# A change to a kernel

A Trainium2 kernel in raw Bass. Each change is traced through the code before it is run; then its result is given, and at the end why.

## The inputs

From the reference program:

~~~python
D_MODEL = 1024
BATCH = 1
SEQ = 1024
DEPTH = 2
DEC_BATCH = 8
DEC_SEQ = 1
PAST_LEN = 1024
PAGE_SIZE = 128
N_A_LAYERS = DEPTH // 2
N_B_LAYERS = DEPTH - N_A_LAYERS
D_RNN = D_MODEL
LRU_HEADS = 8
LRU_BLOCK = D_RNN // LRU_HEADS
LRU_CONV_W = 4
LRU_C = 8.0
N_HEADS = 16
HEAD_DIM = 64
N_KV_HEADS = 4
GROUP = N_HEADS // N_KV_HEADS
Q_WIDTH = N_HEADS * HEAD_DIM
L_CMP = 32
D_CMP = 16
CMP_HIDDEN = 128
L_SEL = 64
TOP_N = 8
WINDOW = 512
Q_BLOCK = 128
ROT_DIM = HEAD_DIM // 4
ROPE_THETA = 500000.0
N_KV_SLOTS = 4
D_FF = 3 * D_MODEL
FFN_CONV_W = 3
N_MOD = 6
EPS = 1e-6
NEG_INF = -1e30
FORCED_SCORE = 1e6
kernel_name = 'hawk_nsa_yoco_decode_step'
~~~

The reference program's inputs, by name, type and shape:

~~~text
x_prompt: float32 [1, 1024, 1024]
x_sample: float32 [8, 1, 1024]
c_prompt: float32 [1, 1024]
c_sample: float32 [8, 1024]
cache_nsa_kv: float32 [80, 128, 4, 4, 64]
page_table: int32 [8, 8]
state_nsa_win: float32 [8, 512, 2, 4, 64]
state_lru_h: float32 [1, 8, 1024]
state_lru_conv: float32 [1, 8, 3, 1024]
state_ffn_conv: float32 [2, 8, 2, 6144]
w_mod: float32 [2, 1024, 6144]
b_mod: float32 [2, 6144]
g_norm: float32 [2, 4, 1024]
w_lru_in: float32 [1, 1024, 2048]
b_lru_in: float32 [1, 2048]
w_lru_conv: float32 [1, 4, 1024]
b_lru_conv: float32 [1, 1024]
w_lru_gate: float32 [1, 2, 8, 128, 128]
b_lru_gate: float32 [1, 2, 1024]
lru_lambda: float32 [1, 1024]
w_lru_out: float32 [1, 1024, 1024]
g_kv: float32 [1024]
w_mod_kv: float32 [1024, 2048]
b_mod_kv: float32 [2048]
w_kv: float32 [1024, 1536]
pe_cmp: float32 [2, 32, 64]
w_cmp1: float32 [2, 2048, 128]
b_cmp1: float32 [2, 128]
w_cmp2: float32 [2, 128, 64]
w_nsa_qg: float32 [1, 1024, 1072]
w_nsa_out: float32 [1, 1024, 1024]
w_ffn_in: float32 [2, 1024, 6144]
w_ffn_conv: float32 [2, 3, 6144]
b_ffn_conv: float32 [2, 6144]
w_ffn_out: float32 [2, 3072, 1024]
~~~

## The kernel

This version passes the check below. Parts that the changes do not touch are left out, as marked.

~~~python
import numpy as np
import concourse.bass as bass
from concourse import mybir
F32 = mybir.dt.float32
F32R = mybir.dt.float32r
I32 = mybir.dt.int32
ALU = mybir.AluOpType
ACT = mybir.ActivationFunctionType
AXX = mybir.AxisListType.X
ds = bass.ds
P = 128
D = 1024
KT = D // P
NPR = 1024
NS = 8
TOK = NPR + NS
NCH = 3
CH = TOK // NCH
# ... lines 19 to 32 left out
PAGES = 8
# ... lines 34 to 48 left out
T_Q = T_KV + 12
T_O = T_Q + 9
T_FFN1 = T_O + 8
# ... lines 52 to 64 left out
def build(nc, a, o):
# ... lines 66 to 78 left out
    w_raw = [sb(f"w_raw{i}", [P, 1024]) for i in range(2)]
# ... lines 80 to 84 left out
    ident = sb("ident", [P, P])
# ... lines 86 to 92 left out
    deps, zero, one = misc[:, 0:1], misc[:, 1:2], misc[:, 2:3]
# ... lines 94 to 97 left out
    v_new = sb("v_new", [NS, 2, 256])
# ... lines 99 to 107 left out
    def view(name, region, shape, dt=F32, at_byte=0):
        assert at_byte + 4 * int(np.prod(shape[1:])) <= REG * 5
        return sb(name, shape, dt, offset=reg[region] + at_byte)
    def pack(names, region):
        out, off = {}, 0
        for n, shape, dt in names:
            out[n] = view(n, region, shape, dt, off)
# ... lines 115 to 117 left out
    X = view("X", 4, [P, KT, TOK])
    HA = [view("hA_hi", 1, [P, KT, TOK], F32R), view("hA_lo", 2, [P, KT, TOK], F32R)]
    SS = [view("s_hi", 0, [P, KT, TOK], F32R), view("s_lo", 3, [P, KT, TOK], F32R)]
    HB = [view("hB_hi", 2, [P, KT, WIDE], F32R), view("hB_lo", 3, [P, KT, WIDE], F32R)]
    OS = [view("o_lo", 2, [P, KT, TOK], F32R), view("o_hi", 3, [P, KT, TOK], F32R)]
    XQ = view("xq", 4, [P, KT * TOK + 16])
    QR = XQ[:, 0:KT * TOK].rearrange("p (k t) -> p k t", t=TOK)
    Y = view("gelu_y", 3, [P, KT, TOK])
    O1 = view("O1", 1, [P, KT, TOK])
    O0 = view("O0", 0, [P, KT, TOK])
    G = [view("g_hi", 1, [P, PAIRS, TOK], F32R), view("g_lo", 1, [P, PAIRS, TOK], F32R, REG // 2)]
    mw = [view(f"mw{i}", 1 + i // 2, [P, 4, 1024], F32, i % 2 * 16384) for i in range(4)]
    mrow = view("mrow", 3, [P, 4, 512])
    cT = view("cT", 3, [P, KT * NC], F32, 8192)
    def norm_bufs(region):
        return pack([(f"{n}_{region}", [P, TOK], F32) for n in ("sq0", "sq1", "t0", "t1", "h0", "h1")], region)
    NB = {r: norm_bufs(r) for r in (0, 1, 2)}
    WX = [(view(f"wx_hi{r}", r, [P, 1024], F32R, 16640), view(f"wx_lo{r}", r, [P, 1024], F32R, 20736)) for r in range(2)]
# ... lines 136 to 138 left out
    L = pack([("lu", [P, TOK + 3], F32), ("uc", [P, TOK], F32), ("hs", [P, TOK], F32), ("tr", [P, TOK], F32),
# ... lines 140 to 142 left out
    def kvbuf(name, shape, dt, off):
        return view(name, 0, shape, dt, off)
# ... lines 145 to 168 left out
    C = pack([("w1k", [P, 16, P], F32), ("w1v", [P, 16, P], F32), ("w2", [P, 2, 64], F32), ("pe", [P, 2, 16], F32),
              ("hid", [P, 2, 4, 64], F32), ("kc", [P, 2, 2, 64], F32), ("vc", [P, 2, P], F32),
              ("cadd", [P, QT, 64], F32), ("cmul", [P, QT, 64], F32), ("m1", [P, QT, 16], F32), ("m2", [P, QT, 16], F32),
              ("im0", [P, 2, 64], F32), ("im", [P, 2, 16], F32), ("top", [P, 2, 8], F32), ("im2", [P, 2, 16], F32),
              ("cm", [P, 8], F32), ("cs", [P, 8], F32), ("ct", [P, 4, P], F32)], 3)
    C["b1c"] = misc[:, 6:8]
    qpk, qsw = view("qpk", 3, [P, 2, TOK]), view("qsw", 3, [P, 2, TOK], F32, 8 * TOK)
    OC = view("oc", 2, [P, KT, TOK])
    vall = view("vall", 0, [P, NS, PAGES, 256])
    sbuf_s = [view(f"pages{i}", 3 + i, [P, PAGES, 768]) for i in range(2)]
    skw = [view(f"kwin{i}", 3 + i, [P, 2, 512], F32, 24576) for i in range(2)]
    vwin = view("vwin", 3, [P, NS, 4, 256])
# ... lines 181 to 186 stand in the diff
        off = start
        out = []
        for n, shape, dt in items:
            out.append(sb(n, shape, dt, offset=off))
            off += (4 * int(np.prod(shape[1:])) + 31) // 32 * 32
        assert off <= limit, (off, limit)
        return out
    (sw1k, sw2, sE, kcs, s_c, s_hm, s_smp, sg48, sgate, snm, ssum, sim_, stop_, sim2, ssel, pnew, ptab) = run_of(
        spots["rms"], spots["rms"] + 3 * 4128,
        [("sw1k", [P, 16, P], F32), ("sw2", [P, 2, 64], F32), ("sE", [NS, P], F32), ("kcs", [P, 2, 63], F32), ("s_c", [P, 64], F32),
         ("s_hm", [P, 16], F32), ("s_smp", [P, NS], F32), ("sg48", [P, 3, 16], F32), ("sgate", [P, 3], F32), ("snm", [P, 3], F32),
         ("ssum", [P, 3], F32), ("sim_", [P, 17], F32), ("stop_", [P, 8], F32), ("sim2", [P, 17], F32), ("ssel", [P, 17], F32),
         ("pnew", [P, 2, NS], F32), ("ptab", [1, NS * PAGES], I32)])
    aw0 = wbase
    vcs, qp0, qp1 = run_of(aw0 + 3776, aw0 + 16384, [("vcs", [P, NS, 256], F32), ("qpad0", [P, NS, 2, 32], F32),
# ... lines 202 to 205 left out
    s_w = sb("s_w", [P, 513], offset=aw0 + 3776 + 2 * 8192)
    PA = nc.alloc_psum_tensor("PA", [P, NCH, 512], F32).ap()
    PB = nc.alloc_psum_tensor("PB", [P, NCH, 512], F32).ap()
    PC = nc.alloc_psum_tensor("PC", [P, 512], F32).ap()
    PD = nc.alloc_psum_tensor("PD", [P, 512], F32).ap()
    PS = [PA, PB]
    S = {}
    def sem(n):
        if n not in S:
            S[n] = nc.alloc_semaphore(n)
        return S[n]
# ... lines 217 to 226 left out
    def rows_of(pe, landed, bank, cs=csil, tiles=mt, loaded="mt_in"):
        pe.wait_ge(sem(loaded), landed)
        for k in range(KT):
            q = 32 * (k % 4)
            mm = pe.matmul(bank[q:q + 32, 0:2 * P].rearrange("p (e n) -> p e n", n=P), cs[:, NC * k:NC * k + 32],
# ... lines 232 to 238 left out
    def ffn_mod(pe, c, p):
        n = c * PAIRS + (p + 12)
        pe.wait_ge(sem("md_ev"), n)
        rows_of(pe, n * 16 + 16, PC)
# ... lines 243 to 247 left out
        fold_of(pe, n, PD[:, 2 * q * NC:2 * (q + 1) * NC])
    def row_out(act, p, bank, rows=mr):
        act.wait_ge(sem("md_rows"), p + 1)
        after(act, sem("md_fold"), p)
        act.activation(rows, bank[:, 0:2 * P].rearrange("p (e n) -> p e n", n=P), ACT.Copy).then_inc(sem("md_ev"), 1)
    def add_bias(dve, d0, n, src, folded):
        t = d0 + FIRST
        dst = modT[:, t:t + n, :] if isinstance(d0, int) else modT[:, ds(t, n), :]
# ... lines 256 to 265 left out
    def mod_load(sp, p, tiles=mt):
        after(sp, sem("md_rows"), p)
        t = p * 2 + FIRST
        src = a["mw"][t:t + 2] if isinstance(p, int) else a["mw"][ds(t, 2)]
        sp.dma_start(tiles, src.rearrange("t p n -> p t n")).then_inc(sem("mt_in"), 16)
# ... lines 271 to 293 left out
    def square(act, n, k, src):
# ... lines 295 to 297 left out
        act.activation(c3(out) if src.ndim == 3 else out, src, ACT.Square).then_inc(sem("nsq_ready"), 1)
# ... lines 299 to 303 left out
    def warm(pe, bank, products):
        for _ in range(products):
            pe.matmul(bank[:, 0:P], ident, ident, start=True, stop=True, skip_group_check=True)
# ... lines 307 to 328 left out
    FFN_EV = {0: 24, 1: 72 + 12 + 9 + 8}
    FFN_DONE = {0: 24, 1: 149}
    def ffn_vec(l, name, k, f):
        return v(name, f + (l * 144 + k * 48 if name == "w_ffn_conv" else l * 48))
    def ffn_act(act, l):
        E0, D0, t0 = FFN_EV[l], FFN_DONE[l], (T_FFN0, T_FFN1)[l]
        act.wait_ge(sem("x_spill"), (64, 192)[l])
        def pair(c, p, mod):
            n = c * PAIRS + (p + FT * l)
            for b, u in enumerate(("ua", "ub")):
                if p == 0:
                    act.wait_ge(sem("tile_done"), c * 16 + (D0 + b + 1) - 8 * (0 if isinstance(c, int) and c == 0 else 1))
                else:
                    act.wait_ge(sem("tile_done"), c * 16 + (D0 + 2 * p + b + 1))
                after(act, sem("conv_done"), n * 2 - (1 - b))
                act.activation(c3(F[u][:, 2:2 + WIDE]), PS[(D0 + b) % 2][:, :, 0:CW], ACT.Copy).then_inc(sem("ev_act"), 1)
# ... lines 345 to 351 left out
    def ffn_dve(dve, l):
        t0 = (T_FFN0, T_FFN1)[l]
# ... lines 354 to 395 left out
        def gated(c, p, n):
# ... lines 397 to 402 left out
            dve.tensor_tensor(G[1][:, p, :], F["g32"], G[0][:, p, :].bitcast(F32), ALU.subtract).then_inc(sem("g_ready"), 1)
        def sums_out(c, first):
            for n in range(KT):
                dve.wait_ge(sem("tile_done"), c * 16 + (D0 + 10 + n + 1 if not (first == "last") else D0 + 8 + n + 1))
                ps = PS[(D0 + n) % 2][:, :, 0:CH]
                dst = c3(O0[:, n, :])
                if first is True:
                    dve.tensor_copy(dst, ps).then_inc(sem("ev_dve"), 1)
                else:
                    dve.tensor_tensor(dst, dst, ps, ALU.add).then_inc(sem("ev_dve"), 1)
# ... lines 413 to 436 left out
    def ffn_pe(pe, tile, norm_tiles, l):
        t0 = (T_FFN0, T_FFN1)[l]
# ... lines 439 to 446 left out
        def up(c, p, w, ws=None):
            for b in range(2):
                pe.wait_ge(sem("w_split"), w + b + 1)
# ... lines 450 to 454 left out
        def down(c, w, last_chunk=False):
            if last_chunk:
                pe.wait_ge(sem("w_split"), w + 1)
                for ks in ((0, 1, 2), (3,)):
                    pe.wait_ge(sem("g_ready"), c * PAIRS + (ks[-1] + 1 + FT * l))
                    for b in range(2):
# ... lines 461 to 464 left out
                        if ks[-1] == 3:
                            mm.then_inc(sem("tile_done"), 1)
            else:
                pe.wait_ge(sem("g_ready"), c * PAIRS + (PAIRS + FT * l))
            for d in range(1 if last_chunk else 0, 4):
                pe.wait_ge(sem("w_split"), w + d + 1)
# ... lines 471 to 505 left out
        use, at_use = {}, 0
# ... lines 507 to 513 left out
    def kv_act(act):
# ... lines 515 to 520 left out
        for n in range(12):
# ... lines 522 to 525 left out
            act.wait_ge(sem("tile_done"), KV_DONE + n + 1)
# ... lines 527 to 529 left out
            act.activation(c3(kb[n % 2]), PS[n % 2][:, :, 0:CW], ACT.Copy).then_inc(sem("ev_act"), 1)
# ... lines 531 to 540 left out
    def kv_pe(pe, tile, norm_tiles, first_tiles):
# ... lines 542 to 558 left out
        for n in range(2, 12):
            pe.wait_ge(sem("w_split"), T_KV + n + 1)
# ... lines 561 to 571 left out
    def kv_dve(dve):
# ... lines 573 to 584 left out
        def used(n):
            kind, t = n // 2, n % 2
            if kind < 2:
                for half in range(2):
                    for par in range(2):
                        src = kb[n % 2][half * 64:half * 64 + 64, 0:NPR].rearrange("p (n m two) -> p m n two", m=8, two=2)
                        cp = dve.tensor_copy(K2[kind][par * 64:par * 64 + 64, :, 2 * t + half, :], src[:, :, :, par])
                cp.then_inc(sem("kb_used"), 1)
            elif n in ROT:
# ... lines 594 to 597 left out
                for c in range(3):
                    u = USE[n] + c
                    dve.wait_ge(sem("aux_done"), u + 1)
                    cs = slice(c * CH, (c + 1) * CH)
                    dve.tensor_tensor(kx[:, cs], PCD[u % 2][:, 0:CH], sinT[:, cs], ALU.mult).then_inc(sem("aux_used"), 1)
# ... lines 603 to 608 left out
            else:
# ... lines 610 to 617 left out
                dve.tensor_copy(v_new[0:NS, b, t * P:(t + 1) * P], PCD[u % 2][0:NS, 0:P]).then_inc(sem("aux_used"), 1)
# ... lines 619 to 628 left out
        dve.wait_ge(sem("tile_done"), KV_DONE + 12)
# ... lines 630 to 642 left out
    def edge_lo(dve, shift):
        dve.tensor_tensor(HB[1][:, :, NPR:TOK], ts, HB[0][:, :, NPR:TOK].bitcast(F32), ALU.subtract)
        dve.tensor_copy(HB[1][:, :, WIDE - 3:WIDE], mrows(shift)[:, :, 0:3])
        dve.tensor_tensor(HB[1][:, :, TOK:TOK + NC], mrows(shift), HB[0][:, :, TOK:TOK + NC].bitcast(F32),
                          ALU.subtract).then_inc(sem("edge_lo"), 1)
        dve.drain()
    def lo_row(dve, hn, scale, k):
        dve.wait_ge(sem("hi_done"), 8 * hn + k + 1)
        dve.scalar_tensor_tensor(HB[1][:, k, 0:NPR], X[:, k, 0:NPR], mcol(scale, k), HB[0][:, k, 0:NPR].bitcast(F32),
                                 ALU.mult, ALU.subtract).then_inc(sem("h_ready"), 1)
# ... lines 653 to 663 left out
    def q_hi(act, first, last):
        for k in range(first, last):
            if k < KT - 1:
                act.wait_ge(sem("hb_free"), k + 1)
            else:
                act.wait_ge(sem("tile_done"), KV_DONE + 12)
            hi_row(act, 7, k)
    def norm_act(act, n, x_done, scale):
# ... lines 672 to 681 left out
        act.activation(rms[:, NPR:TOK], PD[:, 0:NS], ACT.Sqrt, bias=deps).then_inc(sem("sqrt_done"), 1)
        act.wait_ge(sem("rms_spread2"), n // 2)
        act.activation(rms[:, 0:512], PC, ACT.Copy)
        act.activation(rms[:, 512:1024], PD, ACT.Copy).then_inc(sem("rms_out"), 1)
    Q_EV, Q_DONE = 84, 132
    def q_pe(pe, tile):
        for n in range(2, 9):
            pe.wait_ge(sem("w_split"), T_Q + n + 1)
# ... lines 690 to 695 left out
        pe.transpose(PD[0:NS, 0:48], rms[0:48, NPR:TOK], ident[0:48, 0:48]).then_inc(sem("gt_done"), 1)
    def q_rows(n):
        return XQ[:, n * TOK:n * TOK + WIDE] if n < 8 else kx
    def q_act(act):
        act.wait_ge(sem("x_spill"), 128)
        for n in range(9):
            act.wait_ge(sem("tile_done"), Q_DONE + n + 1)
            after(act, sem("q_scaled"), n)
            act.activation(c3(q_rows(n)), PS[n % 2][:, :, 0:CW], ACT.Copy).then_inc(sem("ev_act"), 1)
        act.wait_ge(sem("q_scaled"), 9)
        act.activation(rms, kx[:, 0:TOK], ACT.Tanh, scale=0.5).then_inc(sem("gate_tanh"), 1)
    def q_dve(dve):
# ... lines 708 to 718 left out
        dve.tensor_scalar(gsmp, PD[0:NS, 0:48], 0.5, 0.5, ALU.mult, ALU.add).then_inc(sem("gates_ready"), 1)
# ... lines 720 to 733 left out
    def stage_c_pe(pe):
# ... lines 735 to 741 left out
        compress_pe(pe, lambda kv, m: K2[kv][:, m, :, :], [PA[:, 0, :], PA[:, 1, :]]).then_inc(sem("hid_done"), 1)
        pe.wait_ge(sem("hid_ready"), 1)
        for half in range(2):
            pe.matmul(PB[64 * half:64 * half + 64, 0, 0:126], C["w2"][:, 0, :],
                      C["hid"][:, 0, half:4:2, 0:63], start=True, stop=True)
        for half in range(2):
# ... lines 748 to 784 left out
    def stage_c_act(act):
# ... lines 786 to 795 left out
        for u in range(16):
# ... lines 797 to 802 left out
            act.activation(flat(C["ct"]), PB[:, u % 2, :], ACT.Copy).then_inc(sem("ct_ready"), 1)
            act.wait_ge(sem("oc_mm"), u + 1)
            act.activation(OC[:, t * 4:t * 4 + 4, i * P:(i + 1) * P], PCD[u % 2].rearrange("p (r n) -> p r n", n=P),
                           ACT.Copy).then_inc(sem("oc_done"), 1)
# ... lines 807 to 820 left out
    def stage_c_dve(dve):
# ... lines 822 to 824 left out
        dve.tensor_tensor(C["b1c"], PD[:, 0:2], vec[:, VC["b_cmp1"]:VC["b_cmp1"] + 2], ALU.add).then_inc(sem("b1_ready"), 1)
        dve.drain()
        dve.wait_ge(sem("kc_done"), 1)
        for half in range(2):
            hs = slice(64 * half, 64 * half + 64)
            vs = slice(64 * half, 64 * half + 63)
            dve.tensor_copy(C["kc"][hs, :, half, 0:63], PB[hs, 0, 0:126].rearrange("p (t n) -> p t n", n=63))
            cp = dve.tensor_copy(C["vc"][vs, :, 64 * half:64 * half + 64], PB[vs, 1, 0:128].rearrange("p (t n) -> p t n", n=64))
        cp.then_inc(sem("kc_ready"), 1)
# ... lines 834 to 837 left out
        def shifted(u):
# ... lines 839 to 848 left out
            dve.tensor_tensor(s3, ps, bn(C["cm"], i), ALU.subtract).then_inc(sem("cs_ready"), 1)
# ... lines 850 to 852 left out
        for u in range(16):
# ... lines 854 to 862 left out
            dve.tensor_reduce(C["cs"], s3, AXX, ALU.add)
            dve.drain()
            if i == 0:
                dve.tensor_scalar(C["cs"], C["cs"], 1e-30, None, ALU.max)
# ... lines 867 to 869 left out
            dve.tensor_tensor(s3, s3, bn(C["cs"], i), ALU.mult).then_inc(sem("pc_done"), 1)
# ... lines 871 to 911 left out
    def pack_in(sp):
        sp.wait_ge(sem("kb_rotated"), 4)
        for dst, src in ((cosT, a["cos_packed"]), (sinT, a["sin_packed"])):
            sp.dma_start(dst, src).then_inc(sem("qpk_in"), 16)
        sp.wait_ge(sem("kc_done"), 1)
        sp.wait_ge(sem("qpk_out"), 16 * 6)
        for i, dst in enumerate((qpk, qsw)):
            sp.dma_start(dst, q_dram[i].rearrange("(t p) c -> p t c", p=P)).then_inc(sem("qpk_in"), 16)
# ... lines 920 to 966 left out
    def att_pe(pe):
# ... lines 968 to 972 left out
        def scores(g):
            r, t, i = BLOCKS[GROUPS[g][0]]
            after(pe, sem("max_done"), 2 * (g - 1))
            for b, k, x, n, w in runs(g, False):
                for half in range(2):
                    hs = slice(64 * half, 64 * half + 64)
# ... lines 979 to 1020 left out
    def att_act(act):
        def copy_out(g):
# ... lines 1023 to 1025 left out
            act.activation(to, of, ACT.Copy).then_inc(sem("pt0_ready"), 1)
            if g % 2:
                act.wait_ge(sem("t1_done"), g + 1)
                to, of = half_rows(g, 1)
                act.activation(to, of, ACT.Copy).then_inc(sem("pt_odd_ready"), 1)
# ... lines 1031 to 1044 left out
    def att_dve(dve):
        def maxima(g):
# ... lines 1047 to 1049 left out
            for half in range(2):
# ... lines 1051 to 1054 left out
                for b, k, x, n, w in runs(g, True):
                    ps, pb = PS[half][:, g % 2, n * P:(n + w) * P], ring[half][:, x * P:(x + w) * P]
                    nm = nmx[:, (2 * j + b) % 16, half:half + 1]
                    first = 3e38 if k == branch_tiles(i, b)[0] else nm
# ... lines 1059 to 1072 left out
        def add(j):
            r, t, i = BLOCKS[j]
            dve.wait_ge(sem("pv_done"), LAST_GROUP[j] + 1)
            dst = OC[:, r + 4 * t, i * P:(i + 1) * P]
            dve.tensor_tensor(dst, dst, PS[j % 2][:, 2, 0:P], ALU.add).then_inc(sem("oc_added"), 1)
# ... lines 1078 to 1089 left out
    def stage_c_pool(pool):
        for u in range(16):
# ... lines 1092 to 1099 left out
            pool.tensor_tensor(blocks(pb[:, 512:1024], i), blocks(pb[:, 0:512], i),
                               gtok[:, i, t * 8:t * 8 + 8].unsqueeze(2).broadcast_to([P, 8, seen(i)]), ALU.mult).then_inc(sem("pg_ready"), 1)
    def att_pool(pool):
        for u in range(NU):
# ... lines 1104 to 1107 left out
            pool.tensor_tensor(pmark, zero[0:1], zero[0:1], ALU.add)
# ... lines 1109 to 1116 left out
    FILL = (PAGES + 1) * 16
# ... lines 1118 to 1123 left out
    def smp_pe(pe):
# ... lines 1125 to 1129 left out
        def key_rows():
            pe.wait_ge(sem("qpad_ready"), 2)
            for q in range(0, NS, 2):
                for b in range(2):
                    for s in (q, q + 1):
                        new_rows(pe, s, 1, rows(PA[:, 2, :], b, 1, s), lambda t: k_new[:, b, t, s:s + 1])
        for s in range(NS + 1):
            if s < NS:
# ... lines 1138 to 1141 left out
                out = [PB[:, 1 + kv, 0:260].rearrange("p (g c) -> p g c", c=65) for kv in range(2)]
                for kv in range(2):
                    for m in range(16):
                        rhs = big[:, :, kv * 256 + (m % 8) * 32:kv * 256 + (m % 8) * 32 + 32].rearrange("p j (g b) -> p j g b", b=8)
                        dst = out[kv][:, :, 1:65] if m < 8 else out[kv][:, :, 0:64]
                        mm = pe.matmul(dst.rearrange("p g (j b) -> p j g b", b=8), (sw1k if kv == 0 else sw1v)[:, m, :],
# ... lines 1148 to 1151 left out
            if s >= 1:
# ... lines 1153 to 1155 left out
                for half in range(2):
                    pe.matmul(PC[64 * half:64 * half + 64, 0:126], sw2[:, 0, :], shid[:, 0, half:4:2, 0:63], start=True,
                              stop=True, skip_group_check=True)
                for g in range(4):
                    mm = pe.matmul(PD[0:63, g * 64:(g + 1) * 64], shid[:, 1, g, 0:63], sw2[:, 1, :], start=True, stop=True,
                                   skip_group_check=True)
                mm.then_inc(sem("skc_done"), 1)
            if s < NS:
                for c in range(2):
                    new_rows(pe, s, 1, rows(PA[:, c, :], 0, 512, s), lambda t: big[:, 4 * c:4 * c + 4, 512 + t * P:512 + (t + 1) * P])
                new_rows(pe, s, 1, rows(PB[:, 0, :], 0, 512, s), lambda t: skw[s % 2][:, t, :]).then_inc(sem("page_used"), 1)
            if s >= 1:
                pe.wait_ge(sem("skc_ready"), s)
                mm = new_rows(pe, s - 1, 0, rows(PA[:, 2, :], 64, 63, s - 1), lambda t: kcs[:, t, :])
        mm.then_inc(sem("ss_done"), 1)
        pe.matmul(PD[:, 256:304], sE, gsmp, start=True, stop=True, skip_group_check=True).then_inc(sem("sgate_mm"), 1)
        pe.wait_ge(sem("pc_ready"), 1)
        pe.matmul(PC[:, 0:64], perm, s_c, start=True, stop=True).then_inc(sem("simp_mm"), 1)
        pe.wait_ge(sem("sp_ready"), 1)
        pe.transpose(PD[0:64, 0:P], s_c, ident).then_inc(sem("sT_done"), 1)
# ... lines 1176 to 1210 stand in the diff
            if s:
                act.wait_ge(sem("skc_done"), s)
            for kv in range(2):
                gl = act.activation(shid[:, kv, :, 0:63], hidden(PB[:, 1 + kv, :]), ACT.Gelu_apprx_tanh,
# ... lines 1215 to 1226 stand in the diff
            act.activation(OS[1][:, k, :], OC[:, k, :], ACT.Copy).then_inc(sem("o_hi"), 1)
    def smp_dve(dve):
        for b in range(2):
            dve.memset(flat(qpad[b]), 0.0)
        dve.drain()
        for b, src in enumerate((ts, QR[:, :, NPR:TOK])):
            for par in range(2):
                for t in range(2):
                    for half in range(2):
                        hs = slice(64 * half, 64 * half + 64)
                        c0 = 16 * par + 8 * t + 4 * half
                        cp = dve.tensor_copy(qpad[b][hs, par:NS:2, t, c0:c0 + 4],
                                             src[hs, 4 * t:4 * t + 4, par:NS:2].rearrange("p r s -> p s r"))
            cp.then_inc(sem("qpad_ready"), 1)
        for s in range(NS):
            dve.wait_ge(sem("skc_done"), s + 1)
            dve.tensor_copy(kcs, PC[:, 0:126].rearrange("p (t n) -> p t n", n=63))
            dve.tensor_copy(vcs[0:63, s, :], PD[0:63, 0:256]).then_inc(sem("skc_ready"), 1)
# ... lines 1245 to 1257 left out
        dve.tensor_copy(s_c[:, 0:63], PA[:, 2, 64:127])
        shifted(0, s_c, 63)
        dve.tensor_copy(s_w[:, 1:512], PB[:, 0, 1:512])
        dve.memset(s_w[:, 0:1], NEG)
        dve.tensor_copy(s_w[:, 512:513], PA[:, 2, 1:2])
        shifted(1, s_w, 513)
        dve.wait_ge(sem("sgate_mm"), 1)
        for b in range(3):
            dve.tensor_tensor(sg48[:, b, :], PD[:, 256 + b * 16:272 + b * 16], s_hm, ALU.mult)
# ... lines 1267 to 1271 left out
        dve.tensor_scalar(s_c[:, 0:63], s_c[:, 0:63], sgate[:, 0:1], None, ALU.mult).then_inc(sem("sp_ready"), 1)
        q4 = PC[:, 0:64].rearrange("p (j q) -> p j q", q=4)
# ... lines 1274 to 1278 left out
        dve.memset(sim_[:, 15:17], FORCED)
        normalised(1, s_w, 513, sgate[:, 2:3])
        dve.drain()
        dve.tensor_scalar(pnew[:, 1, :], s_smp, s_w[:, 512:513], None, ALU.mult).then_inc(sem("sp_ready"), 1)
        select_blocks(dve, sim_.unsqueeze(1), ssel.unsqueeze(1), stop_.unsqueeze(1), sim2.unsqueeze(1), 1)
        dve.drain()
        dve.tensor_tensor(s_s[:, 0:1024].rearrange("p (j k) -> p j k", k=64), PA[:, 0:2, :].rearrange("p c (j k) -> p (c j) k", k=64),
                          ssel[:, 0:16].unsqueeze(2).broadcast_to([P, 16, 64]), ALU.add)
        dve.tensor_copy(s_s[:, 1024:1025], PA[:, 2, 0:1])
        shifted(2, s_s, 1025)
        normalised(2, s_s, 1025, sgate[:, 1:2])
# ... lines 1290 to 1313 stand in the diff
            dve.tensor_tensor(OS[0][:, k, :], OC[:, k, :], OS[1][:, k, :].bitcast(F32), ALU.subtract).then_inc(sem("o_ready"), 1)
        dve.drain()
    def smp_sp(sp):
        sp.wait_ge(sem("sel_ready"), 16)
        sp.wait_ge(sem("oc_done"), 16)
        sp.wait_ge(sem("q_back"), 16 * 4)
        sp.dma_start(ptab, a["page_table"]).then_inc(sem("ptab_in"), 16)
        for dst, n in ((sw1k, "w1k"), (sw1v, "w1v"), (sw2, "w2"), (perm, "rowsum"), (sE, "rows"), (s_hm, "head_of_row"), (s_smp, "sample_of_row")):
            sp.dma_start(flat(dst), a[n]).then_inc(sem("smp_in"), 16)
        sp.wait_ge(sem("ptab_in"), 16)
        def pages(s, src, dst, name):
            for j in range(PAGES):
                page = sp.value_load(ptab[0:1, s * PAGES + j:s * PAGES + j + 1], min_val=0, max_val=NPHYS - 1)
                sp.dma_start(dst(j), a[src][ds(page, 1)].rearrange("o p n -> (o p) n")).then_inc(sem(name), 16)
        for s in range(NS):
# ... lines 1329 to 1331 left out
            if s >= 2:
                sp.wait_ge(sem("page_used"), s - 1)
            pages(s, "pages", lambda j: sbuf_s[s % 2][:, j, :], f"page_in{s % 2}")
            sp.dma_start(flat(skw[s % 2]), a["kwin"][s]).then_inc(sem(f"page_in{s % 2}"), 16)
            if s >= 1:
                pages(s - 1, "pages_v", lambda j: vall[:, s - 1, j, :], "vall_in")
        pages(NS - 1, "pages_v", lambda j: vall[:, NS - 1, j, :], "vall_in")
        sp.wait_ge(sem("page_used"), NS - 1)
        for s in range(NS):
            sp.dma_start(vwin[:, s, :, :].rearrange("p k n -> p (k n)"), a["vwin"][s]).then_inc(sem("vwin_in"), 16)
    @block.sync
    def _(sp):
        for dst, src in ((cT, a["cT"]), (vec, a["vec"]), (fold, a["fold"]), (ident, a["ident"])):
            sp.dma_start(dst, src).then_inc(sem("const_in"), 16)
# ... lines 1346 to 1350 left out
        def tile_load(t, b):
            after(sp, sem("w_split"), t - 1)
            src = a["w"][t] if isinstance(t, int) else a["w"][ds(t, 1)].rearrange("o p n -> (o p) n")
            sp.dma_start(w_raw[b], src).then_inc(sem(f"w_in{b}"), 16)
        def stream(t0, t1):
            n = (t1 - t0) // 2
            if n:
                rolled(sp, 0, n, lambda i: [tile_load(i * 2 + t0 + c, (t0 + c) % 2) for c in range(2)])
            if (t1 - t0) % 2:
                tile_load(t1 - 1, (t1 - 1) % 2)
        tile_load(0, 0)
        tile_load(1, 1)
# ... lines 1363 to 1367 left out
        def gate_weights(j):
            after(sp, sem("gate_mm"), j * 3)
            src = a["gw"][j] if isinstance(j, int) else a["gw"][ds(j, 1)].rearrange("o p n -> (o p) n")
            sp.dma_start(L["gw"], src).then_inc(sem("gw_in"), 16)
        gate_weights(0)
        tile_load(2, 0)
        tile_load(3, 1)
        with sp.Fori(1, KT) as j:
            tile_load(j * 2 + 2, 0)
            tile_load(j * 2 + 3, 1)
# ... lines 1378 to 1380 left out
        for n in range(KT):
            if n + 2 < KT:
                tile_load(T_LRUO + n + 2, n % 2)
# ... lines 1384 to 1396 left out
        def ffn_loads(l, t0, x_done, h_done):
            stream(t0, t0 + 4)
            tile_load(t0 + 4, (t0 + 4) % 2)
            spill(x_done)
            tile_load(t0 + 5, (t0 + 5) % 2)
# ... lines 1402 to 1404 left out
            if l == 0:
                for p in range(1, PAIRS):
                    if p == 3:
                        stream(t0 + 6, t0 + 8)
                    mod_load(sp, 12 + p)
                def chunk(c):
                    for n in range(12):
                        tile_load((c - 1) * 12 + (t0 + 8 + n), n % 2)
# ... lines 1413 to 1415 left out
                stream(t0 + 56, t0 + 72)
            else:
                stream(t0 + 6, t0 + 72)
# ... lines 1419 to 1424 left out
        stream(T_KV, T_KV + 6)
        spill(16)
        sp.wait_ge(sem("md_fold"), 32)
        for dst, src in ((cosT, a["cos"]), (sinT, a["sin"])):
            sp.dma_start(dst, src).then_inc(sem("rope_in"), 16)
        stream(T_KV + 6, T_KV + 8)
        sp.wait_ge(sem("tile_done"), 124)
        sp.dma_start(perm, a["perm"]).then_inc(sem("rope_in"), 16)
        stream(T_KV + 8, T_O)
        sp.wait_ge(sem("tile_done"), 141)
        for dst, n in ((C["w1k"], "w1k"), (C["w1v"], "w1v"), (C["w2"], "w2"), (C["pe"], "pe"), (C["cadd"], "cadd"),
                       (C["cmul"], "cmul"), (C["m1"], "m1"), (C["m2"], "m2"), (wmask, "wmask")):
            sp.dma_start(flat(dst), a[n]).then_inc(sem("cmp_in" if n in ("w1k", "w1v", "w2", "pe") else "att_in"), 16)
        sp.wait_ge(sem("csil_kept"), 1)
        sp.wait_ge(sem("kb_used"), 12)
        sp.wait_ge(sem("kb_out0"), 16 * 6)
        sp.wait_ge(sem("kb_out1"), 16 * 6)
        pack_out(sp)
        for u in range(16):
            mod_load_c(sp, u)
# ... lines 1445 to 1454 stand in the diff
            sp.dma_start(o["y"][:, k * TOK:(k + 1) * TOK], X[:, k, :]).then_inc(sem("out_y"), 16)
        sp.wait_ge(sem("out_y"), 16 * KT)
        sp.wait_ge(sem("out_copy"), 16 * 5)
        sp.wait_ge(sem("kb_out0"), 16 * 6)
        sp.wait_ge(sem("kb_out1"), 16 * 6)
        sp.wait_ge(sem("out_lru"), 32)
# ... lines 1461 to 1473 stand in the diff
                split(None, (t0 + i) % 2, 16 * ((t0 + i) // 2 + 1), done, WX[r] if i == 2 else None)
        def splits(t0, n, d0):
            rolled(pool, 0, n // 2, lambda i: [split(None, (t0 + c) % 2, i * 16 + 16 * ((t0 + c) // 2 + 1),
                                                     i * 2 + (d0 + c - 1)) for c in range(2)])
            if n % 2:
                split(None, (t0 + n - 1) % 2, 16 * ((t0 + n - 1) // 2 + 1), d0 + n - 2)
        def ffn_splits(t0, d0):
            first_splits(t0, 8, d0, 0)
            done = [-1, 0, 1, 2, 4, 6, 8, 10, 11, 12, 13, 14]
            rolled(pool, 1, CHUNKS, lambda c: [split(None, (t0 + i) % 2, c * 96 + 16 * ((t0 + 8 - 12 + i) // 2 + 1),
                                                     c * 16 + (d0 - 8 + done[i])) for i in range(12)])
            for i, d in enumerate((-1, 0, 2, 4)):
                split(None, (t0 + i) % 2, 16 * ((t0 + 68 + i) // 2 + 1), d0 + 88 + d)
        pool.memset(zero, 0.0)
        pool.drain()
        splits(T_LRU, 24, 0)
        ffn_splits(T_FFN0, 24)
        first_splits(T_KV, 12, 120, 1)
# ... lines 1492 to 1498 stand in the diff
        act.wait_ge(sem("const_in"), 16 * 4)
        act.activation(csil[:, 0:KT * NC], cT, ACT.Silu).then_inc(sem("csil_ready"), 1)
        act.wait_ge(sem("lru_prep"), 1)
        act.activation(sp2, ts[:, :, 0], ACT.Exp).then_inc(sem("exp_lam"), 1)
        def squares(n, src, ready):
            b = NB[NREG[n]]
            for k in range(KT):
                if k % 2 == 0:
                    act.wait_ge(ready[k // 2], 16)
                if k >= 2 :
                    act.wait_ge(sem("sq_used"), 4 * n + k - 1)
                act.activation(b[f"sq{k % 2}_{NREG[n]}"], src[:, k, :], ACT.Square).then_inc(sem("sq_ready"), 1)
            act.wait_ge(sem("sq_used"), 4 * n + 8)
            act.activation(c3(rms), PA[:, :, 0:CH], ACT.Sqrt, bias=deps).then_inc(sem("sqrt_done"), 1)
        def root(n):
            act.wait_ge(sem("col_sums"), n // 2 + 1)
            act.activation(rst, PA[:, 0, 0:KT + 1], ACT.Sqrt, bias=deps).then_inc(sem("sqrt_done"), 1)
            if n < 7:
                for half in range(2):
                    act.wait_ge(sem("rms_spread"), n + half)
                    act.activation(rms[:, half * 512:half * 512 + 512], PCD[half], ACT.Copy).then_inc(sem("row_out"), 1)
        def modulate(n, dst, scale, shift):
            b = NB[NREG[n]]
            for k in range(KT):
                act.wait_ge(sem("t_ready"), k + 1)
                t, h = b[f"t{k % 2}_{NREG[n]}"], b[f"h{k % 2}_{NREG[n]}"]
                act.activation(dst[0][:, k, 0:NPR], t[:, 0:NPR], ACT.Identity, bias=mcol(shift, k), scale=mcol(scale, k))
# ... lines 1526 to 1530 left out
        for b in range(4):
            act.wait_ge(sem("mod_mm"), b + 1)
            act.activation(mrow[:, b, :], PB[:, b, :] if b < 3 else PC, ACT.Copy).then_inc(sem("mod_row"), 1)
        act.wait_ge(sem("prep_done"), 1)
        modulate(0, HA, 1, 0)
        def lru_gates(j):
            row_out(act, j, PD)
            for c in range(NCH):
                act.wait_ge(sem("gate_mm"), j * 3 + c + 1)
                act.activation(mark, deps[0:1, :], ACT.Copy)
                if c == 0:
                    after(act, sem("ti_used"), j)
                cs = slice(c * CH, (c + 1) * CH)
                act.activation(L["tr"][:, cs], PC[:, 0:CH], ACT.Tanh, bias=v("b_lru_gate", j), scale=0.5)
                act.activation(L["ti"][:, cs], PD[:, 0:CH], ACT.Tanh, bias=v("b_lru_gate", j + 8),
# ... lines 1546 to 1557 left out
        def lru_tail():
            j = KT - 1
            row_out(act, j, PD)
            for c in range(NCH):
# ... lines 1562 to 1564 left out
                cs = slice(c * CH, (c + 1) * CH)
# ... lines 1566 to 1574 left out
                act.activation(L["lq"][:, cs], L["lq"][:, cs], ACT.Identity, bias=lhalf, scale=0.5).then_inc(sem("t3_ready"), 1)
            act.wait_ge(sem("root_used"), j)
            for c in range(NCH):
                cs = slice(c * CH, (c + 1) * CH)
                act.activation(rms[:, cs], L["tr"][:, cs], ACT.Sqrt).then_inc(sem("root_ready"), 1)
        def lru_y(j):
            act.drain()
            act.wait_ge(sem("tile_done"), j * 2 + 1)
            act.activation(mark, deps[0:1, :], ACT.Copy)
            act.activation(c3(kslice(Y, j)), PA[:, :, 0:CH], ACT.Gelu_apprx_tanh, bias=v("b_lru_in", j)).then_inc(sem("ev_act"), 1)
        def lru_u(j):
            act.drain()
            act.wait_ge(sem("tile_done"), j * 2 + 2)
# ... lines 1588 to 1607 left out
        for n in range(KT):
            act.wait_ge(sem("tile_done"), 16 + n + 1)
            square(act, 1, n, PS[n % 2][:, :, 0:CH])
            act.activation(c3(O1[:, n, :]), PS[n % 2][:, :, 0:CH], ACT.Copy).then_inc(sem("ev_act"), 1)
# ... lines 1612 to 1628 left out
        for n in range(KT):
            act.wait_ge(sem("tile_done"), 141 + n + 1)
            square(act, 5, n, PS[(141 + n) % 2][:, :, 0:CH])
            act.activation(c3(O1[:, n, :]), PS[(141 + n) % 2][:, :, 0:CH], ACT.Copy).then_inc(sem("ev_act"), 1)
# ... lines 1633 to 1640 left out
    def _(pe):
# ... lines 1642 to 1648 left out
        def tile(t, ws, ps, acts, K=KT, kw=P, off=0, h0=None, between=None, hs="h_ready", width=CH, freed=None):
            whi, wlo = (w_hi[ws], w_lo[ws]) if isinstance(ws, int) else ws
            for k in range(K):
                if h0 is not None:
                    pe.wait_ge(sem(hs), h0 + k + 1)
                w0 = k * kw + off
                for n, (w, x) in enumerate(((whi, acts[0]), (whi, acts[1]), (wlo, acts[0]))):
                    for c in range(NCH):
                        mm = pe.matmul(PS[ps][:, c, 0:width], w[:, w0:w0 + P], x[:, k, c * width:(c + 1) * width],
                                       start=(k == 0 and n == 0), stop=(k == K - 1 and n == 2))
                if freed and k < K - 1:
                    mm.then_inc(sem(freed), 1)
                if between and k >= KT - NCH:
                    between(k - (KT - NCH))
            mm.then_inc(sem("tile_done"), 1)
# ... lines 1664 to 1680 left out
        def norm_tiles(t, p0, hn, evicted, n):
            r = NREG[n]
            root = NB[r][f"t0_{r}"]
            for b in range(2):
                pe.wait_ge(sem("w_split"), t + b + 1)
# ... lines 1686 to 1709 left out
            pe.matmul(PD[:, 0:NS], ones, rms[:, NPR:TOK], start=True, stop=True).then_inc(sem("part_sums"), 1)
# ... lines 1711 to 1716 left out
            for k, b in [(k, b) for k in range(KT - 2) for b in range(2)] + [(6, 0), (7, 0), (6, 1), (7, 1)]:
                pe.wait_ge(sem("h_ready"), 8 * hn + k + 1)
                mm = terms(b, k, ((w_hi, HB[1]),), False, k == KT - 1)
                if k == KT - 1:
                    mm.then_inc(sem("tile_done"), 1)
                if (k, b) == (3, 1):
                    spread()
        def first_tiles(t, p0, hn, evicted):
            pe.wait_ge(sem("edge_hi"), hn)
            for part in range(2):
                if part:
                    pe.wait_ge(sem("edge_lo"), hn)
                for b in range(2):
                    if part == 0:
                        pe.wait_ge(sem("w_split"), t + b + 1)
                        after(pe, sem("ev_act"), evicted + b)
                    whi, wlo = w_hi[(t + b) % 2], w_lo[(t + b) % 2]
                    for k in range(KT):
                        if b == 0:
                            pe.wait_ge(sem("h_ready" if part else "hi_done"), 8 * hn + k + 1)
                        for n, (w, x) in enumerate(((whi, HB[1]),) if part else ((whi, HB[0]), (wlo, HB[0]))):
                            for c in range(NCH):
                                mm = pe.matmul(PS[(p0 + b) % 2][:, c, 0:CW], w[:, k * P:(k + 1) * P],
                                               x[:, k, c * CW:(c + 1) * CW], start=(part == 0 and k == 0 and n == 0),
                                               stop=(part == 1 and k == KT - 1))
                    if part == 1:
                        mm.then_inc(sem("tile_done"), 1)
        def lru_mod(j):
            after(pe, sem("gate_ev"), j * 3)
            rows_of(pe, j * 16 + 16, PD)
            if not isinstance(j, int) or j > 0:
                pe.wait_ge(sem("ev_act"), j * 2 + 2)
                fold_of(pe, j, PB[:, 2, CH:CH + 2 * NC])
        def gate_chunk(j, c):
# ... lines 1751 to 1756 left out
            pe.matmul(PC[:, 0:CH], L["gw"][:, 0:P], x, start=True, stop=True)
            if c == 0:
                pe.wait_ge(sem("md_ev"), j + 1)
            pe.matmul(PD[:, 0:CH], L["gw"][:, P:2 * P], x, start=True, stop=True).then_inc(sem("gate_mm"), 1)
        def lru_pair(j):
            for b in range(2):
                pe.wait_ge(sem("w_split"), j * 2 + b + 1)
# ... lines 1764 to 1766 left out
                first = isinstance(j, int) and j == 0
                tile(None, b, b, HA, h0=0 if first and b == 0 else None,
                     between=None if first or b else lambda c: gate_chunk(j - 1, c))
# ... lines 1770 to 1779 left out
            x = L["uc"][:, c * CH:(c + 1) * CH]
            pe.matmul(GB[c][0], L["gw"][:, 0:P], x, start=True, stop=True)
            if c == 0:
                pe.wait_ge(sem("md_ev"), KT)
            pe.matmul(GB[c][1], L["gw"][:, P:2 * P], x, start=True, stop=True).then_inc(sem("gate_mm"), 1)
        pe.wait_ge(sem("gate_ev"), 3 * KT)
        pe.wait_ge(sem("md_add"), 7)
        fold_of(pe, 8, PB[:, 2, CH:CH + 2 * NC])
        def project(t0, p0, ev0, acts, n, ready):
            def pair(i):
                for b in range(2):
# ... lines 1791 to 1797 stand in the diff
            pe.wait_ge(sem("ev_act"), 16 + n - 1)
            if n == 1:
                pe.wait_ge(sem("md_add"), 8)
            tile(None, n % 2, n % 2, SS, h0=0 if n == 0 else None, hs="s_ready")
            if n < 4:
                pe.wait_ge(sem("md_ev"), 8 + n)
                rows_of(pe, 16 * (9 + n), PC)
            if 1 <= n <= 4:
                fold_of(pe, 8 + n, PD[:, 2 * (n - 1) * NC:2 * n * NC])
        stats(pe, 1, (sem("ev_act"), 24))
        ffn_pe(pe, tile, norm_tiles, 0)
        stats(pe, 3, (sem("ev_dve"), CHUNKS * 8))
# ... lines 1810 to 1814 left out
        project(T_O, 141, 93, [OS[1], OS[0]], KT, "o_ready")
# ... lines 1816 to 1819 left out
    def _(dve):
# ... lines 1821 to 1859 left out
        def normed_samples(src, r=rms[:, NPR:TOK]):
            dve.tensor_tensor(ts, src[:, :, NPR:TOK], r.unsqueeze(1).broadcast_to([P, KT, NS]), ALU.mult)
            dve.drain()
        def modulate(n, src, dst, scale, shift):
# ... lines 1864 to 1878 left out
            for k in range(KT + 1):
# ... lines 1880 to 1884 left out
                if k >= 1:
                    dve.wait_ge(sem("hi_done"), k)
                    dve.tensor_tensor(dst[1][:, k - 1, 0:NPR], b[f"h{(k - 1) % 2}_{NREG[n]}"][:, 0:NPR],
                                      dst[0][:, k - 1, 0:NPR].bitcast(F32), ALU.subtract).then_inc(sem("h_ready"), 1)
            dve.drain()
        def residual(r, n, src, gate, scale=None, shift=None):
# ... lines 1891 to 1969 left out
        def lru_state(j):
            q, am, hs = L["lq"], L["am"], L["hs"]
# ... lines 1972 to 1976 left out
            dve.tensor_tensor(hs[:, NPR:TOK], q[:, NPR:TOK], ts[:, 0, :], ALU.add).then_inc(sem("lq_used"), 1)
# ... lines 1978 to 1984 left out
            dve.tensor_tensor(kslice(SS[1], j), hs, kslice(SS[0], j).bitcast(F32), ALU.subtract).then_inc(sem("s_ready"), 1)
            dve.drain()
        def lru_tail():
            j = KT - 1
            tr, ti, q, am, uc, hs = (L[n] for n in ("tr", "ti", "lq", "am", "uc", "hs"))
            for c in range(NCH):
                cs = slice(c * CH, (c + 1) * CH)
# ... lines 1992 to 2001 left out
            for c in range(NCH):
                cs = slice(c * CH, (c + 1) * CH)
# ... lines 2004 to 2110 left out
    s, t, half, r = row // 16, row % 16 // 8, row % 8 // 4, row % 4
# ... lines 2112 to 2201 left out
~~~

## The check

Each version is built for the chip and then run in the instruction-level simulator with its race detector on. The run must end, and the outputs must be finite and agree with the reference within bounds. A version can fail by a data race, a semaphore race, a deadlock, NaN or inf, wrong values, a read of memory that it has not written, or a refusal by the build. The simulator fills memory that was never written with NaN and refuses most reads of bytes that still belong to an earlier tile.

## Change 1, to the kernel above

~~~diff
--- before.py
+++ after.py
@@ -181,6 +181,8 @@
     pT = view("pT", 4, [P, 13, P])
     pnT = view("pnT", 4, [NS, 2, P], F32, 13 * 512)
     s_s = view("s_s", 4, [P, 1025], F32, 28672)
+    wo_raw = view("wo_raw", 4, [P, 1024], F32, 8192)
+    WO = (view("wo_hi", 4, [P, 1024], F32R, 12288), view("wo_lo", 4, [P, 1024], F32R, 16384))
     spot = [at[0]]
     at[0] = wbase + 24576
     def run_of(start, limit, items):
@@ -1176,35 +1178,44 @@
         pe.wait_ge(sem("sp_ready"), 2)
         for k in range(4):
             mm = pe.transpose(PC[:, k * P:(k + 1) * P], s_w[:, k * P:(k + 1) * P], ident)
-        mm.then_inc(sem("sT_done"), 1)
-        pe.wait_ge(sem("sp_ready"), 3)
-        for k in range(8):
-            mm = pe.transpose(PA[:, k // 4, (k % 4) * P:(k % 4 + 1) * P], s_s[:, k * P:(k + 1) * P], ident)
-        for b in range(2):
-            mm = pe.transpose(PB[0:NS, 1, b * P:(b + 1) * P], pnew[:, b, :], ident)
-        mm.then_inc(sem("sT_done"), 1)
-        pe.wait_ge(sem("pT_ready"), 1)
-        pe.wait_ge(sem("vwin_in"), 16 * NS)
-        pe.wait_ge(sem("vall_in"), 16 * NS * PAGES)
+        pe.transpose(PB[0:NS, 1, P:2 * P], pnew[:, 1, :], ident).then_inc(sem("sT_done"), 1)
         def value_rows(k, p_of, v_of, start, stop):
             for half in range(2):
                 for q in range(4):
                     s = 4 * half + q
-                    mm = pe.matmul(PA[32 * q:32 * q + 32, half, 0:256], p_of(slice(32 * (s // 2), 32 * (s // 2) + 32)), v_of(s),
+                    mm = pe.matmul(PB[32 * q:32 * q + 32, 2 * half, 0:256], p_of(slice(32 * (s // 2), 32 * (s // 2) + 32)), v_of(s),
                                    start=start, stop=stop, skip_group_check=True)
             return mm
+        pe.wait_ge(sem("pT_early"), 1)
+        pe.wait_ge(sem("vwin_in"), 16 * NS)
+        for k in range(4):
+            value_rows(k, lambda cs: pT[:, 8 + k, cs], lambda s: vwin[:, s, k, :], k == 0, False)
+        value_rows(0, lambda cs: pT[0:63, 12, cs], lambda s: vcs[0:63, s, :], False, False)
+        value_rows(1, lambda cs: pnT[:, 1, cs], lambda s: v_new[0:NS, 1, :], False, False)
+        pe.wait_ge(sem("sp_ready"), 3)
+        for k in range(8):
+            pe.transpose(PA[:, k // 4, (k % 4) * P:(k % 4 + 1) * P], s_s[:, k * P:(k + 1) * P], ident)
+        pe.transpose(PB[0:NS, 1, 0:P], pnew[:, 0, :], ident).then_inc(sem("sT_done"), 1)
+        pe.wait_ge(sem("vall_in"), 16 * NS * PAGES)
+        pe.wait_ge(sem("pT_half"), 1)
+        pe.wait_ge(sem("pT_ready"), 1)
         for k in range(PAGES):
-            value_rows(k, lambda cs: pT[:, k, cs], lambda s: vall[:, s, k, :], k == 0, False)
-        for k in range(4):
-            value_rows(k, lambda cs: pT[:, 8 + k, cs], lambda s: vwin[:, s, k, :], False, False)
-        value_rows(0, lambda cs: pT[0:63, 12, cs], lambda s: vcs[0:63, s, :], False, False)
-        for b in range(2):
-            mm = value_rows(b, lambda cs: pnT[:, b, cs], lambda s: v_new[0:NS, b, :], False, b == 1)
-        mm.then_inc(sem("so_mm"), 1)
+            value_rows(k, lambda cs: pT[:, k, cs], lambda s: vall[:, s, k, :], False, False)
+        value_rows(0, lambda cs: pnT[:, 0, cs], lambda s: v_new[0:NS, 0, :], False, True).then_inc(sem("so_mm"), 1)
         pe.wait_ge(sem("so_rows"), 1)
         for n in range(4):
             mm = pe.transpose(PC[:, n * P:(n + 1) * P], s_w[:, n * P:(n + 1) * P], ident)
         mm.then_inc(sem("so_done"), 1)
+        warm(pe, PA[:, 2, :], 15)
+    def samples_back(eng_copy, t):
+        rows4 = PC.rearrange("p (a t s x) -> p a t s x", a=2, t=2, s=2)
+        for half in range(2):
+            hs = slice(64 * half, 64 * half + 64)
+            for par in range(2):
+                x0 = 48 * par + 8 * t + 4 * half
+                dst = OC[hs, 4 * t:4 * t + 4, NPR + par:TOK:2].rearrange("p r (a s) -> p a s r", a=2)
+                cp = eng_copy(dst, rows4[hs, :, t, :, x0:x0 + 4])
+        return cp
     def smp_act(act):
         for s in range(NS):
             act.wait_ge(sem("shid_done"), s + 1)
@@ -1215,12 +1226,18 @@
                                     bias=C["b1c"][:, kv:kv + 1])
             gl.then_inc(sem("shid_ready"), 1)
         for n, (buf, w) in enumerate(((s_c, 63), (s_w, 513), (s_s, 1025))):
+            if n == 2:
+                act.wait_ge(sem("sT_done"), 2)
+                act.activation(pT[0:64, 12, :], PD[0:64, 0:P], ACT.Copy)
+                act.activation(pT[:, 8:12, :].rearrange("p k n -> p (k n)"), PC, ACT.Copy)
+                act.activation(pnT[:, 1, :], PB[0:NS, 1, P:2 * P], ACT.Copy).then_inc(sem("pT_early"), 1)
             act.wait_ge(sem("sneg_ready"), n + 1)
             act.activation(buf[:, 0:w], buf[:, 0:w], ACT.Exp, bias=snm[:, n:n + 1], scale=SCALE,
                            accum_out=ssum[:, n:n + 1]).then_inc(sem("sexp_done"), 1)
         act.wait_ge(sem("sT_done"), 3)
-        act.activation(pT[:, 0:4, :].rearrange("p k n -> p (k n)"), PA[:, 0, :], ACT.Copy)
-        act.activation(pT[:, 4:8, :].rearrange("p k n -> p (k n)"), PA[:, 1, :], ACT.Copy).then_inc(sem("pT_half"), 1)
+        act.activation(pT[:, 0:4, :].rearrange("p k n -> p (k n)"), PA[:, 0, :], ACT.Copy).then_inc(sem("pT_half"), 1)
+        act.wait_ge(sem("so_done"), 1)
+        samples_back(lambda dst, src: act.activation(dst, src, ACT.Copy), 1)
         for k in range(KT):
             if k == 0:
                 act.wait_ge(sem("so_copied"), 1)
@@ -1290,24 +1307,14 @@
         dve.drain()
         dve.tensor_scalar(pnew[:, 0, :], s_smp, s_s[:, 1024:1025], None, ALU.mult).then_inc(sem("sp_ready"), 1)
         dve.wait_ge(sem("sT_done"), 3)
-        dve.tensor_copy(pT[0:64, 12, :], PD[0:64, 0:P])
-        dve.tensor_copy(pT[:, 8:12, :].rearrange("p k n -> p (k n)"), PC)
-        dve.tensor_copy(pnT, PB[0:NS, 1, 0:2 * P].rearrange("p (b n) -> p b n", n=P))
-        dve.wait_ge(sem("pT_half"), 1)
+        dve.tensor_copy(pT[:, 4:8, :].rearrange("p k n -> p (k n)"), PA[:, 1, :])
+        dve.tensor_copy(pnT[:, 0, :], PB[0:NS, 1, 0:P])
         dve.drain()
         dve.memset(dmark, 0.0).then_inc(sem("pT_ready"), 1)
         dve.wait_ge(sem("so_mm"), 1)
-        dve.tensor_copy(s_w[:, 0:512].rearrange("p (a n) -> p a n", n=256), PA[:, 0:2, 0:256]).then_inc(sem("so_rows"), 1)
+        dve.tensor_copy(s_w[:, 0:512].rearrange("p (a n) -> p a n", n=256), PB[:, 0:3:2, 0:256]).then_inc(sem("so_rows"), 1)
         dve.wait_ge(sem("so_done"), 1)
-        rows4 = PC.rearrange("p (a t s x) -> p a t s x", a=2, t=2, s=2)
-        for t in range(2):
-            for half in range(2):
-                hs = slice(64 * half, 64 * half + 64)
-                for par in range(2):
-                    x0 = 48 * par + 8 * t + 4 * half
-                    dst = OC[hs, 4 * t:4 * t + 4, NPR + par:TOK:2].rearrange("p r (a s) -> p a s r", a=2)
-                    cp = dve.tensor_copy(dst, rows4[hs, :, t, :, x0:x0 + 4])
-        cp.then_inc(sem("so_copied"), 1)
+        samples_back(dve.tensor_copy, 0).then_inc(sem("so_copied"), 1)
         dve.drain()
         for k in range(KT):
             dve.wait_ge(sem("o_hi"), k + 1)
@@ -1445,10 +1452,14 @@
             if u == 0:
                 pack_in(sp)
         smp_sp(sp)
+        sp.wait_ge(sem("page_used"), NS)
+        sp.dma_start(wo_raw, a["w"][T_O]).then_inc(sem(f"w_in{T_O % 2}"), 16)
         sp.wait_ge(sem("so_done"), 1)
-        stream(T_O, T_O + 2)
+        tile_load(T_O + 1, (T_O + 1) % 2)
+        tile_load(T_O + 2, T_O % 2)
+        sp.wait_ge(sem("tile_done"), 142)
         sp.dma_start(X.rearrange("p k t -> p (k t)"), x_dram).then_inc(sem("x_back"), 16)
-        stream(T_O + 2, T_FFN1)
+        stream(T_O + 3, T_FFN1)
         ffn_loads(1, T_FFN1, 24, 40)
         for k in range(KT):
             sp.wait_ge(sem("x_ready"), 24 + k + 1)
@@ -1461,13 +1472,14 @@
         sp.wait_ge(sem("out_ffn"), 32)
     @block.gpsimd
     def _(pool):
-        def split(t, b, landed, done, into=None):
+        def split(t, b, landed, done, into=None, raw=None):
             hi, lo = into or (w_hi[b], w_lo[b])
+            raw = w_raw[b] if raw is None else raw
             pool.wait_ge(sem(f"w_in{b}"), landed)
             after(pool, sem("tile_done"), done)
-            pool.tensor_tensor(hi, w_raw[b], zero.broadcast_to([P, 1024]), ALU.add)
+            pool.tensor_tensor(hi, raw, zero.broadcast_to([P, 1024]), ALU.add)
             pool.drain()
-            pool.tensor_tensor(lo, w_raw[b], hi.bitcast(F32), ALU.subtract).then_inc(sem("w_split"), 1)
+            pool.tensor_tensor(lo, raw, hi.bitcast(F32), ALU.subtract).then_inc(sem("w_split"), 1)
         def first_splits(t0, n, d0, r):
             for i in range(n):
                 done = d0 + (-1, 0, 0, 2, 1)[i] if i < 5 else d0 + i - 1
@@ -1492,7 +1504,9 @@
         splits(T_Q, 9, 132)
         stage_c_pool(pool)
         att_pool(pool)
-        splits(T_O, 8, 141)
+        split(None, T_O % 2, 16 * (T_O // 2 + 1), 140, WO, wo_raw)
+        for i in range(1, 8):
+            split(None, (T_O + i) % 2, 16 * ((T_O + i) // 2 + 1), 140 + i, None)
         ffn_splits(T_FFN1, 149)
     @block.scalar
     def _(act):
@@ -1791,7 +1805,7 @@
                     pe.wait_ge(sem("w_split"), i * 2 + t0 + b + 1)
                     after(pe, sem("ev_act"), i * 2 + ev0 + b - 1)
                     first = isinstance(i, int) and b == 0
-                    tile(None, (t0 + b) % 2, (p0 + b) % 2, acts, h0=0 if first else None, hs=ready)
+                    tile(None, WO if first else (t0 + b) % 2, (p0 + b) % 2, acts, h0=0 if first else None, hs=ready)
             rolled(pe, 0, n // 2, pair)
         for n in range(KT):
             pe.wait_ge(sem("w_split"), T_LRUO + n + 1)
~~~

### Trace

**1. Hunks in order.**
- Views: `wo_raw`, `wo_hi`, `wo_lo` in region 4 at bytes 8192, 12288 and 16384.
- `smp_pe`: value sums move from PA banks 0 and 1 to PB banks 0 and 2. Compressed and window terms run before the selected ones. `pT_early` is new, and 15 `warm` products go to PA bank 2. A helper `samples_back` appears.
- `smp_act`: copies PD, PC and half of PB bank 1 before the third exp, then takes half of the copy-back from PC.
- `smp_dve`: copies PA bank 1 and the other `pnT` half, reads `PB[:, 0:3:2, 0:256]`, then runs `samples_back(..., 0)`.
- `sp`: loads tile T_O into `wo_raw` early; X is reloaded after `tile_done` 142.
- Pool: `split` takes `raw`; the O tiles get a hand-written schedule.
- `project`: the first tile reads `WO`.

**2. Space in region 4.** `pT` is 13*512 = 6656 bytes and `pnT` ends at 7680. The new views span 8192 to 20480. `s_s` starts at 28672. The earlier tenant is `pages1`, 8*768*4 = 24576 bytes, overlapped by the new views. Can the load overwrite page 7 while it is read? `sp.wait_ge(sem("page_used"), NS)` waits for 8, and the eighth increment is on the last matmul that reads `big` or `skw` at s = 7. The trip s = 8 reads only `kcs`, so the load is safe.

**3. Tile numbers.** The LRU tiles take 24 and an FFN 72, so T_KV is 96, T_Q 108, T_O 117 and T_FFN1 125. T_O is odd, so its load increments `w_in1`, and the pool waits for 16*(58+1) = 944, the 59 odd tiles 1 to 117. `tile_load(118, 0)` waits for `w_split` 117, which covers tile 116. `tile_load(119, 1)` waits for 118, so it is issued only after tile 117 has landed and been split; two loads in flight never share `w_in1`. The tail `stream(120, 125)` makes two pairs and one tile, with the right parity.

**4. Pool reuse.** Tile i waits for `tile_done` 140+i. At i = 1 that is 141, the end of tile 116, last user of buffer 0. At i = 3 it is 143, the end of tile 118. At i = 7 it is 147, the end of tile 122. The raw loads into the shared weight buffers still come after `so_done`, so the small sample buffers laid over them have been read by then.

**5. X against WO.** X covers all of region 4. SP waits for `tile_done` 142 first, the end of the tile that reads `WO`. PE reached that tile through `w_split` 118, so the pool has finished with `wo_raw`. Does this wait block tile 117? Its split needs only the early load, and its activations come from `o_ready`, which does not need X. No cycle follows.

**6. First-tile selection.** `first = isinstance(i, int) and b == 0` chooses `WO`. The body of `rolled` is left out. The same flag supplies the only wait on `o_ready`, so trip 0 must be an integer; later trips cannot be settled from the printed lines, and no fault is charged.

**7. Early softmax copies.** PE waits for `sp_ready` 2, transposes `s_w` into PC and `pnew[:, 1, :]` into PB bank 1, and increments `sT_done` to 2. `pnew[:, 1, :]` is written by the DVE instruction carrying that second increment. ACT waits for `sT_done` 2 before the third exp. Could this starve DVE? DVE needs `sexp_done` 2 to reach `sp_ready` 2, and ACT gave that at n = 1. No cycle. PD was transposed at `sT_done` 1.

**8. Early value sums.** PE waits for `pT_early`, then writes PB banks 0 and 2. DVE copied PB bank 0 to `s_w` before `sp_ready` 2, and the hidden values in PB bank 2 were consumed before the `skc` products. Meanwhile DVE reads `PA[:, 0:2, :]` and `PA[:, 2, 0:1]`, other banks. The first term has `start` at k = 0, once per (half, q), hence once per bank and quadrant: half 0, q 0 is bank 0 quadrant 0; half 1, q 3 is bank 2 quadrant 3. Do the transposes between the two parts clear these bits? They land in PA banks 0 and 1 and PB bank 1. The Trainium skill's PSUM page limits a clear to the output's bank and written quadrants, so the sums survive.

**9. Late copies.** After `sT_done` 3, ACT reads PA bank 0 while DVE reads PA bank 1 and then PB bank 1: distinct banks. PE waits for `pT_half` and `pT_ready` before using `pT[:, 0:8]` and `pnT[:, 0]`. The last `value_rows` raises `so_mm`, DVE copies banks 0 and 2 with step 2 and raises `so_rows`, and PE transposes into PC. ACT's old read of PC finished before `pT_early`. `warm` writes PA bank 2, with no reader left.

**10. Copy-back shapes.** `rows4` splits 512 into a=2, t=2, s=2, x=64. The largest x0 is 48+8+4 = 60, and 60:64 fits. Destination and source are both [64, 2, 4 or 2, 4] by dims: a=2, s=2, r=4. ACT writes k = 4 to 7 of OC, DVE k = 0 to 3, so the destinations are disjoint.

**11. Copy-back source.** What orders ACT's reads of PC against DVE's? ACT executes `act.wait_ge(sem("so_done"), 1)` and then `samples_back(lambda dst, src: act.activation(dst, src, ACT.Copy), 1)`. DVE executes `dve.wait_ge(sem("so_done"), 1)` and then `samples_back(dve.tensor_copy, 0)`. Both are released by the same increment. PC is one bank, 512 fp32. Each engine begins with half = 0, par = 0, partitions 0 to 63, then par = 1, then partitions 64 to 127. Only t differs, which picks other columns of the same bank. `so_copied` is raised by DVE after its last copy and waited on by ACT after its own four; it does not separate them.

The PSUM page of the Trainium skill states that ScalarE and VectorE on one bank and quadrant at once raise `PSUM_COLLISION`, reads against reads and disjoint columns included, with wrong data for the readers. The removed code had DVE doing both t values alone, so this overlap is new.

**12. Remaining places.** ACT's `o_hi` writes over `vwin` follow `so_done`, after PE's last value read. ACT reads its own OC columns only at k = 4, several instructions later, with no drain and no wait for its own writes between, and DVE's half is covered by `so_copied`. The left-out lines 1245 to 1257 and 1267 to 1278 do not affect step 11.

**13. Weighing.** Counters, space, accumulation bits and reload order close. Still open are the two unordered readers of `PC`, started together in the same quadrants: a bank conflict. What remains uncertain is whether the check flags two reads, since no byte is written by either. The forecast is a bank conflict reported at the copy-back from PC.

Verdict before the run: it fails with a data race (chance of passing: 42 in 100).

### Result

The version failed with a data race.

~~~text
PsumBankConflict: PSUM bank conflict (core 0): Activation READ(PC) and the earlier DVE READ(PC) both use PSUM bank 6, partitions 0-31, and nothing orders them: the earlier instruction is DVE instruction #3017 and engine Activation is only synchronized with DVE instructions through #3015.
Prior Instruction I-31540 : DVE TensorCopy out=[dt.float32@oc_187_set+1025:[[8256, 64], [2, 4], [1032, 4]]] in=[dt.float32@PC_set+48:[[512, 64], [256, 2], [64, 2], [1, 4]]] 
Current Instruction I-6012 : ACT Activation wait:S[so_done]>=1 out=[dt.float32@oc_187_set+5152:[[8256, 64], [2, 4], [1032, 4]]] in=[dt.float32@PC_set+136:[[512, 64], [256, 2], [64, 2], [1, 4]], 0, 1, 0] func=ActivationFunctionType.Copy 
~~~

## Trying a fix

Step 11 found it: PC offset 48 is DVE's t=0, par=1; ACT's 136 is 128+8, t=1, par=0. Both copies need separate banks, so odd transposes go to PD, already drained. ACT also now rereads its OC writes without the drain that DVE has; one is added.

~~~diff
--- before.py
+++ after.py
@@ -1205,9 +1205,9 @@
         pe.wait_ge(sem("so_rows"), 1)
         for n in range(4):
-            mm = pe.transpose(PC[:, n * P:(n + 1) * P], s_w[:, n * P:(n + 1) * P], ident)
+            mm = pe.transpose((PC, PD)[n % 2][:, n // 2 * P:(n // 2 + 1) * P], s_w[:, n * P:(n + 1) * P], ident)
         mm.then_inc(sem("so_done"), 1)
         warm(pe, PA[:, 2, :], 15)
     def samples_back(eng_copy, t):
-        rows4 = PC.rearrange("p (a t s x) -> p a t s x", a=2, t=2, s=2)
+        rows4 = (PC, PD)[t][:, 0:2 * P].rearrange("p (a s x) -> p a s x", a=2, s=2)
         for half in range(2):
             hs = slice(64 * half, 64 * half + 64)
@@ -1215,5 +1215,5 @@
                 x0 = 48 * par + 8 * t + 4 * half
                 dst = OC[hs, 4 * t:4 * t + 4, NPR + par:TOK:2].rearrange("p r (a s) -> p a s r", a=2)
-                cp = eng_copy(dst, rows4[hs, :, t, :, x0:x0 + 4])
+                cp = eng_copy(dst, rows4[hs, :, :, x0:x0 + 4])
         return cp
     def smp_act(act):
@@ -1239,4 +1239,5 @@
         act.wait_ge(sem("so_done"), 1)
         samples_back(lambda dst, src: act.activation(dst, src, ACT.Copy), 1)
+        act.drain()
         for k in range(KT):
             if k == 0:
~~~

DVE then reads only PC and ACT only PD. PD's last readers finished before pT_early and sp_ready 2, both awaited by PE; so_done still follows all four transposes. Index n = 2a+t maps to bank t, columns a*128, so values hold. No new space or semaphore count is needed. The remaining risk is a fault hidden behind this one, chiefly in the early O-tile load or left-out lines. Chance of passing: 80 in 100.

The patched version passed the check.

The pass confirms that two banks clear the conflict with the split copy-back kept; it does not show that the added `act.drain()` is needed, as no run tested it alone, and the patched version was not run on a chip. The patch cures the fault: ACT and DVE no longer share a bank there. Separate banks were one cure and not the only one, as the text before the diff has it: an order between the two engines' reads would also have met the rule. It gives up no overlap between their copies, only adding the drain before ACT's `o_hi` loop.

## Why change 1 failed

The deciding rule goes by bank and quadrant: two engines on the same bank and quadrant at once conflict, reads against reads and disjoint columns included. It comes from the Trainium skill's PSUM page, and the run's message shows the checker applying it. Before the change, DVE alone copied both t values out of `PC`, so no two engines read the bank there.

On a chip (not run) this is harmful: the page measured `PSUM_COLLISION` with status 1004 and mostly wrong read data for ScalarE reads against VectorE reads.

The trace in hindsight. The forecast was right, and for the reported cause; step 11 decided it. Three slips. Step 1: "half of PB bank 1" is 128 of the bank's 512 columns, on 8 partitions; no finding rests on it. Step 2: the trip s = 8 reads not only `kcs` but also `shid` and `sw2`; neither is `big` or `skw`, so its finding stands. Step 10: "[64, 2, 4 or 2, 4]" should be [64, 2, 2, 4], since a=2, s=2 and r=4; its legality finding stands. These recounted numbers hold: 944, 59 odd tiles, 20480, x0 = 60, `tile_done` 141, 143 and 147.

The result settles step 13's doubt: the checker flags two reads. The patched version keeps the early value sums, `WO` and the reload order, so their closings stand in that run. Step 6 rested on the left-out `rolled`, step 12 on left-out lines. Step 12 let ACT reread its own OC columns with other instructions between; the patched version puts a drain there, so its run does not test that point. No run named a second fault.

To carry over. When two different engines access one PSUM bank, to read or to write, check that something orders their accesses wherever they share a quadrant; disjoint columns and a shared wait on the producer do not separate them.
